# A change to a kernel

A Trainium2 kernel in Tile. Each change is traced through the code before it is run; then its result is given, and at the end why.

## The inputs

From the reference program:

~~~python
D_MODEL = 1024
BATCH = 1
SEQ = 2048
DEPTH = 1
D_MIX = D_MODEL
HEAD_DIM = 64
N_Q_HEADS = 8
N_KV_HEADS = 2
Q_PER_KV = N_Q_HEADS // N_KV_HEADS
D_ATTN = N_Q_HEADS * HEAD_DIM
D_CONV = D_MIX - D_ATTN
CONV_WIDTH = 31
WINDOW = 128
BLOCK = 128
N_BUCKETS = 32
MAX_EXACT = N_BUCKETS // 2
MAX_DISTANCE = 128
D_FF = int(math.ceil(8 * D_MODEL / 3 / 256) * 256)
EPS = 1e-6
D_Q = N_Q_HEADS * HEAD_DIM
D_KV = N_KV_HEADS * HEAD_DIM
D_IN = D_Q + 2 * D_KV + 2 * D_CONV
kernel_name = "hymba_conformer_swa_sink_hybrid"
_drawn_inputs = setup_inputs
def setup_inputs(seed: int = 0) -> dict:
    key = jax.random.key(seed)
    ks = jax.random.split(key, 20)
    f = jnp.float32
    nrm = lambda k, shp, sc: jax.random.normal(k, shp, f) * sc
    gain = lambda k, n: 1.0 + 0.05 * jax.random.normal(k, (n,), f)
    return {
        "x": jax.random.normal(ks[0], (BATCH, SEQ, D_MODEL), f),
        "mix_pre_g": gain(ks[1], D_MODEL),
        "mix_post_g": gain(ks[2], D_MODEL),
        "ffn_pre_g": gain(ks[3], D_MODEL),
        "ffn_post_g": gain(ks[4], D_MODEL),
        "w_in": nrm(ks[5], (D_MODEL, D_IN), D_MODEL ** -0.5),
        "conv_dw": nrm(ks[6], (CONV_WIDTH, D_CONV), CONV_WIDTH ** -0.5),
        "conv_dw_b": nrm(ks[7], (D_CONV,), 0.02),
        "conv_ln_g": gain(ks[8], D_CONV),
        "conv_ln_b": nrm(ks[9], (D_CONV,), 0.02),
        "w_conv_pw": nrm(ks[10], (D_CONV, D_CONV), D_CONV ** -0.5),
        "attn_sinks": nrm(ks[11], (N_Q_HEADS,), 0.5),
        "rel_bias": nrm(ks[12], (N_BUCKETS, N_Q_HEADS), 0.5),
        "w_out": nrm(ks[13], (D_MIX, D_MODEL), D_MIX ** -0.5),
        "w_gate": nrm(ks[14], (D_MODEL, D_FF), D_MODEL ** -0.5),
        "w_up": nrm(ks[15], (D_MODEL, D_FF), D_MODEL ** -0.5),
        "w_down": nrm(ks[16], (D_FF, D_MODEL), D_FF ** -0.5),
    }
def setup_inputs(seed=0):
    import zlib
    import numpy as np
    out = dict(_drawn_inputs(seed))
    spreads = {}
    factors = {'conv_ln_b': 3.676, 'attn_sinks': 8.0}
    for name, (base, spread) in spreads.items():
        noise = np.random.default_rng([zlib.crc32(name.encode()), seed]).standard_normal(out[name].shape)
        drawn = base * np.exp(spread * noise) if base else spread * noise
        out[name] = __import__('jax').numpy.asarray(drawn.astype(out[name].dtype))
    for name, factor in factors.items():
        out[name] = (out[name] * factor).astype(out[name].dtype)
    return out
~~~

## The kernel

This version passes the check below. Parts that the changes do not touch are left out, as marked.

~~~python
import math
from contextlib import ExitStack, contextmanager
import numpy as np
import concourse.bacc as bacc
import concourse.bass as bass
import concourse.tile as tile
from concourse import bass_utils, mybir
from concourse._compat import with_exitstack
from concourse.masks import make_identity
F32 = mybir.dt.float32
F32R = mybir.dt.float32r
BF16 = mybir.dt.bfloat16
I8 = mybir.dt.int8
I32 = mybir.dt.int32
AF = mybir.ActivationFunctionType
ALU = mybir.AluOpType
PSUM = bass.MemoryType.PSUM
DRAM = bass.MemoryType.DRAM
S = 2048
D = 1024
DFF = 2816
P = 128
T = 512
NT = S // T
KC = D // P
NF = DFF // P
TAPS = 31
HALO = TAPS - 1
EPS = 1e-6
AHEAD_OF_ALL = 1 << 20
NEG = -1e30
@with_exitstack
def layer_kernel(ctx, tc, x, xT, cols, rows, sinks, relb, onehot, w_in, w_pw, w_out, w_gate, w_up, w_down, out):
    nc = tc.nc
    ctx.enter_context(nc.allow_non_contiguous_dma(reason="broadcast and skewed constant loads"))
    cst = ctx.enter_context(tc.tile_pool(name="cst", bufs=1))
    sb = ctx.enter_context(tc.tile_pool(name="sb", bufs=1))
    ps = ctx.enter_context(tc.tile_pool(name="ps", bufs=1, space=PSUM))
    dr = ctx.enter_context(tc.tile_pool(name="dr", bufs=1, space=DRAM))
    uid = [0]
    lab = ["X0"]
    def nm(s):
        uid[0] += 1
        return f"{s}@{lab[0]}_{uid[0]}"
    BUFS = dict(x=4, p=4, wx=1, gb=2, hl=8, ql=4, chl=5, mid=4, mb=2, fa=4, at=2, fc=3, glu=2, yt=1, raw=2, w=6, vd=2)
    def t_(tag, shape, dt=F32):
        return sb.tile(list(shape), dt, tag=tag, name=nm(tag), bufs=BUFS[tag])
    def f4(tag, shape=(P, D)):
        return t_(tag, shape)
    def f2(tag, shape=(P, T)):
        return t_(tag, shape)
    def hl(tag):
        return t_(tag, (P, 2, T), F32R)
    def sm(n, dt=F32):
        kind = "A" if lab[0][0] == "G" else lab[0][0]
        return sb.tile([P, 8], dt, tag="sm" + kind, name=nm("sm"), bufs={"C": 8, "W": 4}.get(kind, 16))[:, 0:n]
    def bank(tag, bufs):
        return ps.tile([P, T], F32, tag=tag, name=nm(tag), bufs=bufs)
    mm = lambda: bank("mm", 4)
    tr = lambda: bank("tr", 3)
    ct = lambda: bank("ct", 1)
    act = nc.scalar.activation
    paced = [False]
    pace = {"main": None, "tied": None}
    def dve(op):
        def emit(*args, **kw):
            r = op(*args, **kw)
            if not paced[0]:
                pace["main"] = r.ins
            elif pace["main"] is not None and pace["main"] is not pace["tied"]:
                tc.add_manual_dep(
                    r.ins,
                    pace["main"].name,
                    mybir.DependencyInfo(mybir.DependencyClass.NoSync, mybir.DependencyReason.DATA),
                    reason="conv taps keep pace with the projections",
                )
                pace["tied"] = pace["main"]
            return r
        return emit
    stt = dve(nc.vector.scalar_tensor_tensor)
    vtt = dve(nc.vector.tensor_tensor)
    vts = dve(nc.vector.tensor_scalar)
    ptt = nc.gpsimd.tensor_tensor
    inlane = [False]
    lead_pe = [None]
    def mat(*args, **kw):
        r = nc.tensor.matmul(*args, **kw)
        if not inlane[0]:
            lead_pe[0] = r
        return r
    @contextmanager
    def first_of_all():
        p0 = tc.cur_priority
        tc.cur_priority = p0 - AHEAD_OF_ALL
        yield
        tc.cur_priority = p0
    readers = [None] * 3
    def read_by(r):
        readers.append(r)
    def behind(r, others):
        for x in others:
            if x is not None:
                tc.add_manual_dep(
                    r.ins,
                    x.ins.name,
                    mybir.DependencyInfo(mybir.DependencyClass.Sync, mybir.DependencyReason.DATA),
                    reason="banks are free",
                )
    def tied(r):
        if lead_pe[0] is not None and lead_pe[0] is not r:
            after_first(lead_pe[0], r)
        return r
    later = []
    def defer(n, emit):
        later.append([n, emit])
    def run_later():
        for item in later:
            item[0] -= 1
        while later and later[0][0] <= 0:
            later.pop(0)[1]()
    def split_w(raw, tag, low=None, made=False, on_pool=True):
        w = tag if not isinstance(tag, str) else hl(tag)
        if made:
            nc.sync.dma_start(w[:, 1].bitcast(F32), low)
        act(w[:, 0], raw, AF.Copy)
        if not made:
            (ptt if on_pool else vtt)(w[:, 1], raw, w[:, 0].bitcast(F32), ALU.subtract)
            if low is not None:
                (nc.gpsimd if on_pool or lab[0][0] == "W" else nc.sync).dma_start(low, w[:, 1].bitcast(F32))
        return w
    def weight(src, low, made, raw=None, on_pool=True):
        if raw is None:
            raw = t_("raw", (P, 2, T))
            nc.sync.dma_start(raw, src)
        return [split_w(raw[:, n], "w", low[n], made, on_pool) for n in range(2)]
    def kweight(u, made, raw=None):
        hs = weight(w_in[u].rearrange("p (a b) -> p a b", a=2), lo_in[u], made, raw, u < TAPS0)
        return [(hs[k // 4][:, 0, (k % 4) * P : (k % 4 + 1) * P], hs[k // 4][:, 1, (k % 4) * P : (k % 4 + 1) * P]) for k in range(KC)]
    def rsqrt(ssq, n, mean_over, beside_taps=True):
        v = sm(n)
        y = sm(n)
        t = sm(n)
        vts(v, ssq, 1.0 / mean_over, EPS, ALU.mult, ALU.add)
        vts(y.bitcast(I32), v.bitcast(I32), 1, None, ALU.logical_shift_right)
        vts(y.bitcast(I32), y.bitcast(I32), -1, 0x5F3759DF, ALU.mult, ALU.add)
        for _ in range(3):
            if beside_taps:
                ptt(t, y, y, ALU.mult)
                ptt(t, t, v, ALU.mult)
                nc.gpsimd.tensor_scalar(t, t, -0.5, 1.5, ALU.mult, ALU.add)
                ptt(y, t, y, ALU.mult)
            else:
                vtt(t, y, y, ALU.mult)
                stt(t, v, -0.5, t, ALU.mult, ALU.mult)
                stt(y, t, 1.5, y, ALU.add, ALU.mult)
        return y
    def rsqrt_one(a, b):
        v, y, w, vs = (sm(1) for _ in range(4))
        stt(v, a, EPS, b, ALU.add, ALU.add)
        vts(y.bitcast(I32), v.bitcast(I32), 1, None, ALU.logical_shift_right)
        vts(y.bitcast(I32), y.bitcast(I32), -1, 0x5F3759DF, ALU.mult, ALU.add)
        vts(vs, v, -(2.0**-13), None, ALU.mult)
        for f, d in ((v, -3.0), (v, -12.0), (vs, 3 * 2.0**-5)):
            stt(w, y, f, y, ALU.mult, ALU.mult)
            stt(y, w, d, y, ALU.add, ALU.mult)
        return y
    def after_first(first, r):
        tc.add_manual_dep(
            r.ins,
            first.ins.name,
            mybir.DependencyInfo(mybir.DependencyClass.NoSync, mybir.DependencyReason.DATA),
            reason="order",
        )
    def three(o, pairs, first=True, last=True):
        n = 3 * len(pairs)
        i = 0
        for (sh, sl), (mh, ml) in pairs:
            for a, b in ((sh, mh), (sh, ml), (sl, mh)):
                mat(o, a, b, start=first and i == 0, stop=last and i == n - 1)
                i += 1
    lo_in = dr.tile([2 * KC - 2, 2, P, T], F32, name="lo_in")
    lo_out = dr.tile([2, KC, P, T], F32, name="lo_out")
    ident = cst.tile([P, P], F32, name="ident")
    make_identity(nc, ident)
    NCOL = cols.shape[1]
    colt = cst.tile([P, NCOL], F32, name="colt")
    nc.sync.dma_start(colt, cols)
    w0 = t_("raw", (P, 2, T))
    x0 = []
    for i in range(4):
        xt = f4("x", (P, 2, T))
        for j in range(2):
            if i == 0:
                nc.sync.dma_start(w0[:, j], w_in[0, :, j * T : (j + 1) * T])
            nc.sync.dma_start(xt[:, j], xT[2 * i + j, :, 0:T])
        x0.append(xt)
    ones = cst.tile([P, 1], F32, name="ones")
# ... lines 198 to 206 left out
    lnh = cst.tile([P, 8], F32, name="lnh")
    vts(lnh, colt[:, 20:28], 0.5, None, ALU.mult)
    snk = cst.tile([P, 8], F32, name="snk")
    nc.sync.dma_start(snk, sinks.partition_broadcast(P))
    nsnk = cst.tile([P, 8], F32, name="nsnk")
    vts(nsnk, snk, -1.0, None, ALU.mult)
    mixT = dr.tile([KC, P, S], F32, name="mixT")
    h_scr = dr.tile([S, D], F32, name="h_scr")
    w_join = dr.tile([4, P, D], F32, name="w_join")
    neg = cst.tile([P, 1], F32, name="neg")
    nc.vector.memset(neg, NEG)
    upper = cst.tile([P, P], I8, name="upper")
# ... lines 219 to 222 left out
    kz = cst.tile([P, 2, P + T], F32R, name="kz")
    nc.gpsimd.memset(kz[:, :, 0:P].bitcast(F32), 0.0)
    junk = cst.tile([P, D], BF16, name="junk")
    vtok = cst.tile([P, 5, P], F32, name="vtok")
    glu_scr = dr.tile([4, P, S], F32, name="glu_scr")
    hn_scr = dr.tile([S, D], F32, name="hn_scr")
    y_scr = dr.tile([4, P, S], F32, name="y_scr")
    qs = {}
    started = set()
    def load_x(t):
        lab[0] = f"A{t}"
        xs = []
        for i in range(4):
            xt = f4("x", (P, 2, T))
            nc.sync.dma_start(xt, xT[2 * i : 2 * i + 2, :, t * T : (t + 1) * T].rearrange("c p t -> p c t"))
            xs.append(xt)
        started.add(f"x{t}")
        return [xs]
    rn = {}
    def row_norms(ts, tag):
        lab[0] = f"A{ts[0]}"
        n = 4 * len(ts)
        ssq = sm(n)
        for i in range(n):
            xt = f4(tag)
            r0 = ts[0] * T + i * P
            nc.sync.dma_start(xt, x[r0 : r0 + P])
            act(junk, xt, AF.Square, accum_out=ssq[:, i : i + 1])
        r = rsqrt(ssq, n, D)
        for j, t in enumerate(ts):
            rn[t] = r[:, 4 * j : 4 * j + 4]
    def sum_squares(t, xs):
        lab[0] = f"A{t}"
        acc = f2("gb")
        for i in range(4):
            sq = f4("wx", (P, 2, T))
            act(sq, xs[i], AF.Square)
            for j in range(2):
                if i == 0 and j == 0:
                    continue
                vtt(acc, sq[:, 0] if i == 0 else acc, sq[:, j], ALU.add)
        return acc
    def norm_x(t, xs, acc):
# ... lines 266 to 269 left out
        else:
            o = bank_of()
            for s in range(4):
                mat(o[:, s : s + 1], acc[:, s * P : (s + 1) * P], ones, start=True, stop=True)
            r = rsqrt(o[:, 0:4], 4, D, False)
        dg = f2("gb")
        for s in range(4):
            vts(dg[:, s * P : (s + 1) * P], ident, 0.0, r[:, s : s + 1], ALU.mult, ALU.add)
# ... lines 278 to 280 left out
        for s in range(4):
            nc.tensor.transpose(o[:, s * P : (s + 1) * P], dg[:, s * P : (s + 1) * P], ident)
        rb = f2("gb")
        act(rb, o, AF.Copy)
        yield rb
    def split_x(t, xs, rb, ks):
        lab[0] = f"A{t}"
        hn = []
        for k in ks:
            xk = xs[k // 2][:, k % 2]
            hk = hl(TGA[t][k])
            if rb is None:
                act(hk[:, 0], xk, AF.Copy, scale=g_pre[:, k : k + 1])
                stt(hk[:, 1], xk, g_pre[:, k : k + 1], hk[:, 0].bitcast(F32), ALU.mult, ALU.subtract)
            else:
                stt(xk, xk, g_pre[:, k : k + 1], rb, ALU.mult, ALU.mult)
                act(hk[:, 0], xk, AF.Copy)
                vtt(hk[:, 1], xk, hk[:, 0].bitcast(F32), ALU.subtract)
            hn.append(hk)
        return hn
    def stage_a(t, hn, before_kv, hooks, post=None):
        L = f"A{t}"
# ... lines 303 to 305 left out
        def proj(u):
            w = kweight(u, t > 0, raw0.pop() if raw0 else None)
            o = mm()
            for k in range(KC):
                three(o, [(w[k], (hn[k][:, 0], hn[k][:, 1]))], k == 0, k == KC - 1)
                for _ in range(FILL[k] if t == u == 0 else 0):
                    mat(warm[:, 0:P], ident, ident, start=True, stop=True)
            return o
        def step(u):
            if u in hooks:
                hooks[u]()
            lab[0] = L
        def glu(c, og, oa):
            lab[0] = L
            th = f2("fa")
            if post:
                vtt(th, og, rb, ALU.mult)
# ... lines 323 to 325 left out
            if oa is None:
                oa = yield th
            g = f2("fa")
            stt(g, th, 1.0, oa, ALU.add, ALU.mult)
            if post:
                (ptt if 2 * c < TAPS0 else vtt)(g, g, rb, ALU.mult)
            nc.sync.dma_start(glu_scr[c, :, t * T : (t + 1) * T], g)
            started.add(f"g{t}{c}")
            yield
        for c in range(4):
# ... lines 336 to 344 left out
            if post and c == 1:
                rb = next(post)
                next(glu(0, *late))
            half = glu(c, og, None)
            next(half)
            yield 5.2
# ... lines 351 to 359 left out
        if post:
            kt = f2("fa")
            vtt(kt, ok, rb, ALU.mult)
            ok = kt
        act(kz[:, 0, P:], ok, AF.Copy)
        vtt(kz[:, 1, P:], ok, kz[:, 0, P:].bitcast(F32), ALU.subtract)
        yield 5.2
        step(8)
        ov = proj(9)
        vt = f2("fa")
        if post:
            vtt(vt, ov, rb, ALU.mult)
# ... lines 372 to 376 left out
        for i in range(4):
            oq = proj(10 + i)
            if i == 0:
# ... lines 380 to 384 left out
                nc.vector.tensor_copy(vtok[:, 1:5].rearrange("p a b -> p (a b)"), pv)
            qi = hl("ql")
            if post:
                qt = f2("fa")
                stt(qt, oq, 0.125, rb, ALU.mult, ALU.mult)
                act(qi[:, 0], qt, AF.Copy)
                vtt(qi[:, 1], qt, qi[:, 0].bitcast(F32), ALU.subtract)
            else:
                act(qi[:, 0], oq, AF.Copy, scale=0.125)
                stt(qi[:, 1], oq, 0.125, qi[:, 0].bitcast(F32), ALU.mult, ALU.subtract)
            q.append(qi)
            yield 5.2
            step(10 + i)
        qs[t] = q
    def stage_b(t):
        L = f"B{t}"
# ... lines 401 to 411 left out
                def score(j, n, a, k, g):
                    sl = slice(64 * g, 64 * g + 64)
                    return mat(os[g][:, j], q[2 * ip + j][sl, a, tok], kz[sl, k, win], start=n == 0, stop=n == 2)
# ... lines 415 to 451 left out
        def back(b):
# ... lines 453 to 455 left out
            if not first:
                lab[0] = L
                vd = t_("vd", (P, P))
                vtt(vd, vtok[:, b], vtok[:, b + 1], ALU.subtract)
            for g in range(2):
                lab[0] = L
                hs = slice(4 * g, 4 * g + 4)
                vtt(pr[:, hs], pr[:, hs], rd[:, hs].unsqueeze(2).to_broadcast([P, 4, P]), ALU.mult)
                pg = f4("p", (P, 2, T))
                o = tr()
# ... lines 466 to 485 left out
            def weigh(kb, g):
                sl = slice(64 * g, 64 * g + 64)
                return mat(o[sl], vtok[:, b + 1, sl] if kb else vd[:, sl], pt[g][:, kb], start=kb == kbs[0], stop=kb == kbs[-1])
            lead = weigh(*todo[0])
            with first_of_all():
                for step in todo[1:]:
                    after_first(lead, weigh(*step))
            at = f2("at")
            read_by(act(at, o, AF.Copy))
            c0 = t * T + b * P
            nc.scalar.dma_start(
                mixT[0:4, :, c0 : c0 + P].rearrange("c p t -> p c t"), at.rearrange("p (c t) -> p c t", c=4)
            )
            yield 1.8
# ... lines 500 to 507 left out
    def conv_in(t, c):
        g = t_("glu", (P, 576))[:, 0 : HALO + T]
        if t == 0:
            nc.vector.memset(g[:, 0:HALO], 0.0)
            nc.sync.dma_start(g[:, HALO:], glu_scr[c, :, 0:T])
        else:
            nc.sync.dma_start(g, glu_scr[c, :, t * T - HALO : (t + 1) * T])
        y = f2("fc")
        vts(y, g[:, 0:T], dwh[:, c, 0:1], dwb[:, c : c + 1], ALU.mult, ALU.add)
        return g, y
    def turner(yt, ycs):
        def turn(c):
            b = ct()
            for s in range(4):
                nc.tensor.transpose(b[:, s * P : (s + 1) * P], ycs[c][:, s * P : (s + 1) * P], ident)
            act(yt[:, :, c * P : (c + 1) * P], b.rearrange("p (s c) -> p s c", c=P), AF.Copy)
        return turn
    def stage_taps(t):
        L = f"C{t}"
# ... lines 527 to 537 left out
    def stage_tail(t):
        L = f"C{t}"
        lab[0] = L
        yt = t_("yt", (P, 4, 4 * P))
        ycs = []
        turn = turner(yt, ycs)
        for c in range(4):
            lab[0] = L
            y = f2("fc")
            nc.sync.dma_start(y, y_scr[c, :, t * T : (t + 1) * T])
            ycs.append(y)
# ... lines 549 to 551 left out
    def conv_tail(t, yt):
        L = f"C{t}"
# ... lines 554 to 579 left out
    def spare_tile():
        if not spare:
            spare.append(t_("mb", (P, 2, T)))
        return spare[0]
    def stage_join():
# ... lines 585 to 588 left out
        def load(i):
            if i < len(srcs):
                lab[0] = "J0"
                raws[i] = spare_tile() if i % 2 else f4("wx", (P, 2, T))
                nc.sync.dma_start(raws[i], srcs[i])
# ... lines 594 to 604 left out
        for mp in range(2):
            lab[0] = "J0"
            pair_ = t_("yt", (P, 2, 2, T), F32R)
            left = [split_w(raws[4 + mp][:, m], pair_[:, m], on_pool=False).rearrange("p a (k c) -> p a k c", c=P) for m in range(2)]
            yield 2
            for m in range(2):
                for n in range(2):
                    lab[0] = "J0"
                    o = ct()
                    three(o, [((left[m][:, 0, k], left[m][:, 1, k]), (right[2 * k + n][:, 0], right[2 * k + n][:, 1])) for k in range(4)])
                    z = f2("fa")
                    act(z, o, AF.Copy, scale=0.5)
                    nc.scalar.dma_start(w_join[2 * mp + m, :, n * T : (n + 1) * T], z)
# ... lines 618 to 620 left out
    def stage_x():
        lab[0] = "X0"
        rel = cst.tile([32, 8], F32, name="rel")
        nc.sync.dma_start(rel, relb)
        oh = f2("fa", (P, 2 * P))
        nc.sync.dma_start(oh[0:32], onehot)
        pb = tr()
        mat(pb[0:8, 0 : 2 * P], rel, oh[0:32], start=True, stop=True)
        bs = f2("fa", (P, 2 * P))
        nc.vector.tensor_copy(bs[0:8], pb[0:8, 0 : 2 * P])
        b_scr = dr.tile([8, 2 * P], F32, name="b_scr")
        nc.sync.dma_start(b_scr, bs[0:8])
        yield 8
        lab[0] = "X0"
        flip = f2("fa", (P, P))
        nc.gpsimd.memset(flip, 0.0)
        nc.gpsimd.affine_select(
            out=flip, in_=flip, compare_op=ALU.not_equal, fill=1.0, base=1 - P, pattern=[[1, P]], channel_multiplier=1
        )
        up = t_("mb", (P, 8, P))
        nc.sync.dma_start(up, bass.AP(tensor=b_scr.tensor, offset=b_scr.offset, ap=[[1, P], [2 * P, 8], [1, P]]))
        yield 8
        lab[0] = "X0"
        t = t_("mb", (P, 8, P))
        for n in range(2):
            o = tr()
# ... lines 647 to 650 left out
    def ss(s):
        return slice((s % 4) * P, (s % 4 + 1) * P)
    def block_half(acc, units, n, first, L, bank_of, s0=0):
        cs = slice(n * T, (n + 1) * T)
        for i in range(len(acc)):
            s = i + s0
            lab[0] = L
            o = bank_of()
            three(o, [((a[s // 4][:, 0, ss(s)], a[s // 4][:, 1, ss(s)]), (w[:, 0], w[:, 1])) for a, w in units])
            if first:
                act(acc[i][:, cs], o, AF.Copy)
            else:
                vtt(acc[i][:, cs], acc[i][:, cs], o, ALU.add)
            yield 0.65 * len(units)
    def load_gb(row):
        gb = []
        for n in range(2):
            t = f2("gb")
            nc.sync.dma_start(t, rows[row, n * T : (n + 1) * T].partition_broadcast(P))
            gb.append(t)
        return gb
    def post_scale(acc, gb, r):
        for n in range(2):
            cs = slice(n * T, (n + 1) * T)
            tied(stt(acc[:, cs], acc[:, cs], r, gb[n], ALU.mult, ALU.mult))
    def stage_w(w, spill, G, atag, htag, mtag, bank_of, norm=None):
        L = f"W{w}"
        lab[0] = L
        acc = [f4(atag) for _ in range(4)]
        def acts(gi, ms=None):
            aa = []
            for m in ms or load(gi):
                a = hl(htag)
                act(a[:, 0], m, AF.Copy)
                vtt(a[:, 1], m, a[:, 0].bitcast(F32), ALU.subtract)
                aa.append([a])
            return aa
        stage = spare_tile() if w == 1 else None
        def load(gi):
            ms = []
            for c in range(G * gi, G * gi + G):
                ms.append(stage[:, c % 2] if w == 1 else f2(mtag))
                nc.sync.dma_start(ms[-1], mixT[c, :, w * T : (w + 1) * T])
            return ms
        first = load(0)
        gb = load_gb(0) if w > 1 else None
        if w != 1:
            yield 5.0 if w == 0 else 8.0
            lab[0] = L
        nxt = acts(0, first)
        for gi in range(KC // G):
            aa = nxt
            for n in range(2):
# ... lines 704 to 711 left out
                src = w_out[2 * gi : 2 * gi + 2] if gi < 2 else w_join[2 * gi - 4 : 2 * gi - 2]
                ws = weight(src[:, :, n * T : (n + 1) * T].rearrange("c p t -> p c t"),
                            lo_out[n, 2 * gi : 2 * gi + 2], w > 0, on_pool=False)
                yield from block_half(acc, list(zip(aa, ws)), n, gi == 0, L, bank_of)
        tail = norm_w(w, spill, acc, mtag, gb)
        if norm:
            norm(tail)
        else:
            yield from tail
    def norm_w(w, spill, acc, mtag, gb):
        L = f"W{w}"
        lab[0] = L
        gb = gb or load_gb(0)
        ssq = sm(4)
        for s in range(4):
# ... lines 727 to 733 left out
        for s in range(4):
            lab[0] = L
            post_scale(acc[s], gb, r[:, s : s + 1])
            r0 = w * T + s * P
            if s == (2 if mtag == "fa" else 0):
                xt = f4("wx")
                nc.sync.dma_start(xt, x[r0 : r0 + P])
                vtt(acc[s], xt, acc[s], ALU.add)
            else:
                for n in range(2):
                    cs = slice(n * T, (n + 1) * T)
                    xt = f2(mtag if s == 1 or w > 1 else "fa")
                    nc.sync.dma_start(xt, x[r0 : r0 + P, cs])
                    vtt(acc[s][:, cs], xt, acc[s][:, cs], ALU.add)
# ... lines 748 to 762 left out
    def load_cols(w, k, tag):
        t = f2(tag, (P, 4, P))
        nc.sync.dma_start(t, hn_scr[w * T : (w + 1) * T, k * P : (k + 1) * P].rearrange("(s p) c -> p s c", p=P))
        return t
    def split_f(x, w):
        act(w[:, 0], x, AF.Copy)
        return w
    def lo(x, w, on_pool):
        (ptt if on_pool else vtt)(w[:, 1], x, w[:, 0].bitcast(F32), ALU.subtract)
    OPTAG = {
        0: dict(B11=["x"] * 4, B21=["hl"] * 4, T1=["mid", "mid", "mb", "mb"], T2=["ql"] * 4, T3=["p"] * 4,
                T4=["yt", "yt", "mid", "mid"], B22=["hl"] * 4),
        2: dict(B11=["ql"] * 4, B21=["mid"] * 4, T1=["hl"] * 4, T2=["hl"] * 4, T3=["x"] * 4,
                T4=["yt", "yt", "mb", "mb"], B22=["p"] * 4),
    }
    COLTAG = {0: ["fc", "at", "fc", "at"], 2: ["fc", "at", "fc", "at"]}
    def turned(w, k, bank_of, tag):
        c = load_cols(w, k, tag)
        b = bank_of()
        for s in range(4):
            nc.tensor.transpose(b[:, s * P : (s + 1) * P], c[:, s], ident)
        return b
    def op_tile(ws, ops, n, k, spare):
        tag = OPTAG[ws[0]][n][k]
        if tag == "yt":
            if "yt" not in spare:
                spare["yt"] = t_("yt", (P, 2, 2, T), F32R)
            w = spare["yt"][:, k]
        else:
            w = hl(tag)
        ops.setdefault(n, []).append(w)
        return w
    def stage_h_plain(ws, ops, n, off):
        L = f"H{ws[0]}"
        for k in range(4):
            lab[0] = L
            b = turned(ws[0], k + off, tr if ws[0] else ct, COLTAG[ws[0]][k] if ws[0] else "fa")
            u = f2("gb")
            act(u, b, AF.Copy, scale=g_ffn[:, k + off : k + off + 1])
            nc.scalar.dma_start(hT[ws[0] // 2][k + off], u)
            o = op_tile(ws, ops, n, k, {})
            act(o[:, 0], u, AF.Copy)
            lo(u, o, False)
            yield 2.0
    def stage_h_sums(ws, ops):
        L = f"H{ws[0]}"
        spare = {}
        for k in range(4):
            lab[0] = L
            ct_ = COLTAG[ws[0]]
            g1, g2 = g_ffn[:, k : k + 1], g_ffn[:, k + 4 : k + 5]
            own = t_("chl", (P, 2, T))
            nc.sync.dma_start(own, hT[ws[0] // 2][k :: 4].rearrange("j p t -> p j t"))
            own = own[:, 0], own[:, 1]
            b12 = turned(ws[1], k, tr, ct_[2])
            b22 = turned(ws[1], k + 4, tr, ct_[3])
            r = t_("chl", (P, 2, T))
            t = t_("chl", (P, 2, T))
            act(r[:, 1], b12, AF.Copy, scale=g1)
            b = op_tile(ws, ops, "B22", k, spare)
            act(b[:, 0], b22, AF.Copy, scale=g2)
            yield 1.5
            lab[0] = L
            stt(r[:, 0], b12, g1, own[0], ALU.mult, ALU.subtract)
            stt(t[:, 0], b22, g2, r[:, 0], ALU.mult, ALU.subtract)
            stt(r[:, 1], b22, g2, r[:, 1], ALU.mult, ALU.subtract)
            stt(b[:, 1], b22, g2, b[:, 0].bitcast(F32), ALU.mult, ALU.subtract)
            vtt(t[:, 1], own[1], t[:, 0], ALU.subtract)
            yield 3
            for n, x in (("T1", r[:, 0]), ("T2", t[:, 0]), ("T3", r[:, 1]), ("T4", t[:, 1])):
                lab[0] = L
                o = op_tile(ws, ops, n, k, spare)
                act(o[:, 0], x, AF.Copy)
                lo(x, o, False)
                yield 0.8
    STEPS = [("A", "A11", "B11"), ("C", "S1", "T1"), ("B", "S2", "T2"), ("A", "A12", "B21"),
             ("B", "S3", "T3"), ("C", "S4", "B22"), ("B", "A22", "T4")]
    MATS = [(src, pr) for pr in range(NF // 2) for src in (w_gate, w_up)]
    def product(o, w, op, first):
        n = 0
        for k in range(4):
            ks = slice(k * P, (k + 1) * P)
            for a, b in ((0, 0), (0, 1), (1, 0)):
                mat(o, w[:, a, ks], op[k][:, b], start=first and n == 0, stop=n == 11, skip_group_check=not first)
                n += 1
    def stage_pre(ws, ops, mid, keep):
        PRE, two = PRES[ws[0]], TWO[ws[0]]
        L = f"F{ws[0]}"
# ... lines 851 to 854 left out
        def load(q):
            if q < len(seq) and q % 2 == 0:
                lab[0] = L
                m, half = seq[q]
                raw = t_("raw", (P, 2, T))
                for j in range(2):
                    src, pr = MATS[m + j]
                    nc.sync.dma_start(raw[:, j], src[2 * pr][:, half * T : (half + 1) * T])
                    raws[q + j] = raw[:, j]
        def stored(q):
            return q == len(seq) or q < len(seq) and seq[q][1] and seq[q][0] < two
        def fetch(q):
            if stored(q):
                lab[0] = L
                kept[q] = f2("gb")
                nc.sync.dma_start(kept[q], keep[seq[q][0] if q < len(seq) else 0])
        def split(q):
            if q < len(seq):
                lab[0] = L
                raw = raws.pop(q)
                wops[q] = split_f(raw, hl("w"))
                lo(raw, wops[q], False)
        def seed(q):
            if q < len(seq) and stored(q):
                lab[0] = L
                seeded[seq[q][0]] = mm()
                act(seeded[seq[q][0]], kept.pop(q), AF.Copy)
# ... lines 882 to 885 left out
        for q, (m, half) in enumerate(seq):
# ... lines 887 to 899 left out
            if not half:
                u = f2("fa")
                act(u, o, AF.Copy)
                nc.scalar.dma_start(keep[m], u)
# ... lines 904 to 906 left out
            else:
                if MATS[m][0] is w_gate:
                    sg = f2("fa")
                    act(sg, o, AF.Silu)
                else:
                    vtt(sg, sg, o, ALU.mult)
                    nc.sync.dma_start(mid[0, MATS[m][1]], sg)
            yield 2.76
        early[ws[0]] = kept.pop(len(seq))
    early = {}
    def stage_p1(ws, ops, mid, keep):
        PRE = PRES[ws[0]]
        L = f"F{ws[0]}"
# ... lines 920 to 924 left out
        def loads(m):
            if m < len(MATS):
                lab[0] = L
                src, pr = MATS[m]
                r0 = t_("raw", (P, 2, T))
                nc.sync.dma_start(r0, src[2 * pr].rearrange("p (a b) -> p a b", a=2))
                r1 = t_("chl", (P, 2, T))
                nc.sync.dma_start(r1, src[2 * pr + 1].rearrange("p (a b) -> p a b", a=2))
                raws[m] = dict(A11=r0[:, 0], A12=r0[:, 1], A21=r1[:, 0], A22=r1[:, 1])
        def sums(m):
            if m < len(MATS):
                lab[0] = L
                r = raws[m]
                s12 = t_("chl", (P, 2, T))
                r["S1"], r["S2"] = s12[:, 0], s12[:, 1]
                vtt(r["S1"], r["A21"], r["A22"], ALU.add)
                vtt(r["S2"], r["S1"], r["A11"], ALU.subtract)
                s34 = t_("chl", (P, 2, T))
                r["S3"], r["S4"] = s34[:, 0], s34[:, 1]
                vtt(r["S3"], r["A11"], r["A21"], ALU.subtract)
                vtt(r["S4"], r["A12"], r["S2"], ALU.subtract)
        wops = {}
        kept = {}
        def split(q):
            if q < len(todo):
                m, j, i, n = todo[q]
                lab[0] = L
                wops[q] = split_f(raws[m][STEPS[i][1]], hl("w"))
                lo(raws[m][STEPS[i][1]], wops[q], ws[0] and i in POOL_LO)
        def fetch(m):
            if m < PRE:
                lab[0] = L
                kept[m] = f2("gb")
                nc.sync.dma_start(kept[m], keep[m])
        loads(0)
# ... lines 960 to 965 left out
        for q, (m, j, i, nst) in enumerate(todo):
# ... lines 967 to 973 left out
            if len(ops.get(bn, ())) < 4:
                lh.until(f"S{ws[0]}")
                lab[0] = L
            if j == 0:
                bk = {}
                if not gate:
                    blocks = {}
                    if pre:
                        blocks[3] = f2("fa")
                        nc.sync.dma_start(blocks[3], mid[0, pr])
                if pre:
                    bk["B"] = mm()
                    act(bk["B"], kept.pop(m), AF.Copy)
            first = which not in bk
            if first:
                bk[which] = mm()
            o = bk[which]
            product(o, wops.pop(q), ops[bn], first)
            if i == 0:
                bk["B"] = mm()
                act(bk["B"], o, AF.Copy)
            elif i == 1:
                y5 = f2("gb")
                act(y5, o, AF.Copy)
            elif i == 2:
                x2 = f2("at")
                act(x2, o, AF.Copy)
            else:
                v = {4: y5, 5: x2}.get(i, o)
                if v is not o:
                    vtt(v, v, o, ALU.add)
                if gate:
                    s = f2("fa")
                    act(s, v, AF.Silu)
                    sg[i] = s
                else:
                    s = sg.pop(i)
                    vtt(s, s, v, ALU.mult)
                    blocks[i] = s
                    if i in (3, 4, 6):
                        nc.sync.dma_start(mid[{3: 0, 4: 4, 6: 1}[i], pr], s)
                    if i == 5:
                        a11, a22, a21 = blocks[3], blocks[4], s
                        for to, o_, p_, op, q_ in ((5, a22, a21, ALU.add, a22), (3, a21, a11, ALU.subtract, a21),
                                                   (2, a11, a22, ALU.subtract, a11)):
                            (ptt if ws[0] else vtt)(o_, p_, q_, op)
                            defer(2, lambda a=mid[to, pr], o_=o_: tied(nc.sync.dma_start(a, o_)))
                    if i == 6:
                        (ptt if ws[0] else vtt)(s, s, blocks[3], ALU.subtract)
                        defer(2, lambda a=mid[6, pr], s=s: tied(nc.sync.dma_start(a, s)))
            if j == nst - 4:
                sums(m + 1)
            if j == 1:
                fetch(m + 1)
            if j == nst - 1:
                loads(m + 2)
            yield 2.76
        run_later()
        run_later()
    def stage_tsums(td):
        L = "G0"
        for pr in range(NF // 2):
            lab[0] = L
            wx = f4("wx", (P, 2, T))
            b = [wx[:, 0], wx[:, 1], f2("fc"), f2("fc")]
            for i, (f, n) in enumerate(((0, 0), (0, 1), (1, 0), (1, 1))):
                tied(nc.sync.dma_start(b[i], w_down[2 * pr + f, :, n * T : (n + 1) * T]))
            yield 5
            b11, b12, b21, b22 = b
            for to, o, p_, q_ in ((0, b11, b12, b11), (2, b12, b22, b12), (1, b22, b22, b11), (3, b21, b21, b22)):
                lab[0] = L
                vtt(o, p_, q_, ALU.subtract)
                nc.sync.dma_start(td[to, pr], o)
                yield 1
    def finish(L, gb, jobs, pool=True):
        lab[0] = L
        n_ = len(jobs)
        ssq = sm(4)
        for j, (rows_, halves) in enumerate(jobs):
            for n in range(2):
                act(junk[:, 0:T], halves[n], AF.Square, scale=D**-0.5, accum_out=ssq[:, 2 * n + j : 2 * n + j + 1])
                vtt(halves[n], halves[n], gb[n], ALU.mult)
            yield 2.0
            lab[0] = L
        vtt(ssq[:, 0:n_], ssq[:, 0:n_], ssq[:, 2 : 2 + n_], ALU.add)
        r = rsqrt(ssq[:, 0:n_], n_, 1, pool and L == "G0")
        for j, (rows_, halves) in enumerate(jobs):
            ht = f4("wx" if L == "G0" else "mid")
            nc.sync.dma_start(ht, h_scr[rows_])
            for n in range(2):
                cs = slice(n * T, (n + 1) * T)
                stt(halves[n], halves[n], r[:, j : j + 1], ht[:, cs], ALU.mult, ALU.add)
                nc.sync.dma_start(out[rows_, cs], halves[n])
            yield 2.0
            lab[0] = L
    def stage_p2(ws, am, td, last=False):
        L = f"G{ws[0]}"
# ... lines 1071 to 1075 left out
        def source(ty, pr):
            if ty in (0, 1, 6):
                n = ty == 6
                return w_down[2 * pr + (ty > 0), :, n * T : (n + 1) * T]
            return td[{2: 1, 3: 2, 4: 3, 5: 0}[ty], pr]
        def load(i):
            if i < len(steps):
                lab[0] = L
                ty, pr = steps[i]
                rawa[i] = f2("fc" if last else "at" if i < 2 else "fa")
                nc.sync.dma_start(rawa[i], am[ty, pr])
                if pr % 2 == 0:
                    rb = t_("raw" if last else "mb", (P, 2, T))
                    for j in range(min(2, npr - pr)):
                        nc.sync.dma_start(rb[:, j], source(ty, pr + j))
                        rawb[i + j] = rb[:, j]
        def split(i):
            if i < len(steps):
                lab[0] = L
                b = split_f(rawb[i], hl(("ql" if i >= len(steps) - 4 else "w") if last else "hl"))
                lo(rawb.pop(i), b, False)
                a = split_f(rawa[i], hl("hl"))
                lo(rawa.pop(i), a, False)
                opsd[i] = a, b
        def chain(i, b, start, stop):
            a, w = opsd[i]
            ah, al = a[:, 0, ss(b)], a[:, 1, ss(b)]
            for z, (p_, q_) in enumerate(((ah, w[:, 0]), (ah, w[:, 1]), (al, w[:, 0]))):
                mat(banks[b], p_, q_, start=start and z == 0, stop=stop and z == 2, skip_group_check=True)
        kept = {}
        def home(name, tag, b):
            if (name, b // 2) not in kept:
                kept[name, b // 2] = f4(tag, (P, 2, T))
            return kept[name, b // 2][:, b % 2]
        def copy(b, o, src):
            if b % 2:
                act(o, src, AF.Copy)
            else:
                nc.vector.tensor_copy(o, src)
        sse = sm(4) if last else None
        gbs = []
        def rows_of(b, odd):
            r0 = ws[odd] * T + b * P
            return slice(r0, r0 + P)
        def scale_even(h):
            for b in (2 * h, 2 * h + 1):
                lab[0] = L
                c = home("c11", "x", b)
                act(junk[:, 0:T], c, AF.Square, scale=D**-0.5, accum_out=sse[:, b : b + 1])
                ptt(c, c, gbs[0], ALU.mult)
                yield 4.0
        def after(ty, b):
# ... lines 1128 to 1138 left out
            elif ty == 3:
                vtt(home("p7", "x", b), o, home("x2", "p", b), ALU.subtract)
                if b == 3:
                    for n in range(2):
                        gbs.append(t_("glu", (P, 576))[:, 0:T])
                        nc.sync.dma_start(gbs[n], rows[1, n * T : (n + 1) * T].partition_broadcast(P))
                if b == 3 and last:
# ... lines 1146 to 1158 left out
            elif not last:
                copy(b, home("c12", "p", b), o)
                if b % 2:
                    lf.add(f"E{ws[0]}.{b}", finish(L, gbs, [
                        (rows_of(j, 0), (home("c11", "x", j), home("c12", "p", j))) for j in (b - 1, b)], False))
        LAST = 6 if last else 0
        nn = len(steps) - LAST
# ... lines 1166 to 1188 left out
        for b in range(4):
            hts.append(f4("chl"))
            nc.sync.dma_start(hts[b], h_scr[rows_of(b, 0)])
        for b in range(4):
            lab[0] = L
            for i in range(nn, len(steps)):
                chain(i, b, False, i == len(steps) - 1)
            ssq = sm(1)
            act(junk[:, 0:T], banks[b], AF.Square, scale=D**-0.5, accum_out=ssq)
            g = f2("fa")
            vtt(g, banks[b], gbs[1], ALU.mult)
            yield 0.69 * LAST
# ... lines 1201 to 1208 left out
    def since(lane, name, dt):
        return name in lane.done and clk[0] >= lane.done[name] + dt
    class Lane:
        def __init__(self, rate, lag):
            self.lag = lag
            self.rate = rate
            self.rates = {}
            self.items = []
            self.credit = 0.0
            self.done = {}
            self.hold = lambda: False
        def add(self, name, gen, needs=None):
            self.items.append((name, gen, needs))
        def pump(self, dt):
# ... lines 1223 to 1225 left out
            while self.items and self.credit > 0:
                name, gen, needs = self.items[0]
                self.rate = self.rates.get(name, self.rate)
                if needs and not needs():
                    self.credit = 0.0
                    return
                p0 = tc.cur_priority
                tc.cur_priority = p0 + self.lag
                paced[0] = self.lag > 0
                inlane[0] = True
                try:
                    c = next(gen)
                    self.credit = 0.0 if c is None else self.credit - c
                except StopIteration:
                    self.done[name] = clk[0]
                    self.items.pop(0)
                tc.cur_priority = p0
                paced[0] = False
                inlane[0] = False
        def until(self, name):
            while name not in self.done:
                assert self.items, name
                n, gen, needs = self.items[0]
                assert not needs or needs(), n
                was = inlane[0]
                inlane[0] = True
                for c in gen:
                    assert c is not None
                inlane[0] = was
                self.done[n] = clk[0]
                self.items.pop(0)
    RC0, RC1, RC2, RC3, RW0, RW, RB, LC = 0.7, 1.1, 0.4, 0.9, 1.7, 1.25, 0.8, 100
    TAPS0 = 6
    NWARM = 9
    FILL = (2, 2, 2, 2, 2, 1, 0, 0)
    CS = 10
    YC = 3
    YP = 1.5
    YL, YL2 = 12, 20
    RT = 0.36
    RP = 0.1
    NS = 12
    AHEAD = 3
    PRES = {0: 20, 2: 16}
    TWO = {0: 0, 2: 0}
    POOL_LO = (3, 6)
    PRE_S0, PRE_S2 = 22, 16
    H1, H2, H3, H4 = 0, 4, 7, 11
    NH = 24
    JL, JS = 10, 2
    lb = Lane(RB, 0)
    lc = Lane(RC0, LC)
    lw = Lane(RW0, 0)
    lf = Lane(1.2, 0)
    lh = Lane(1.2, 0)
    lt = Lane(RT, 0)
    ld = Lane(2.0, 0)
    lanes = [lb, lc, lw, ld, lf, lh, lt]
    lh.rates = {"N1": 1.2, "S0": 0.9, "H0": 1.2}
    lc.rates = {"T0": RC0, "T1": RC1, "T2": RC2, "T3": RP}
    lw.rates = {"W0": RW0, "C2": RW, "W2": RW, "C3": RW, "W3": RW}
    def run(gen):
        for c in gen:
            clk[0] += c
            for lane in lanes:
                lane.pump(c)
    def mark(gen, name):
        for c in gen:
            yield c
            started.add(name)
    lb.add("X", stage_x(), lambda: "x1" in started)
    lw.add("W0", stage_w(0, True, 2, "x", "hl", "fa", mm), lambda: "A3" in started and "J" in ld.done)
    TGA = [["hl"] * 8, ["mid"] * 4 + ["chl"] * 4, ["hl"] * 8, ["mid"] * 4 + ["hl"] * 4]
    xa = {}
    warm = mm()
    for _ in range(NWARM):
        mat(warm[:, 0:P], ident, ident, start=True, stop=True)
    hn_a = {0: split_x(0, x0, None, range(KC))}
    for t in range(NT):
        lc.add(f"T{t}", stage_taps(t))
    ld.add("J", stage_join(), lambda: "A2" in started)
    for t in range(2):
        ld.add(f"C{t}", stage_tail(t), lambda t=t: since(lc, f"T{t}", CS))
    for t in range(NT):
        hooks = {}
        if t + 1 < NT:
            def h1(t=t + 1):
                xa[t] = load_x(t)
            def h3(t=t + 1):
                xa[t][2] = next(xa[t][2])
            def h4(t=t + 1):
                hn_a[t] = split_x(t, xa[t][0], xa[t][2], range(4))
            def h5(t=t + 1):
                hn_a[t] += split_x(t, xa[t][0], xa[t][2], range(4, KC))
            def h0(t=t + 1):
                row_norms([t] if t == 1 else [2, 3], "p" if t == 1 else "hl")
            def h2(t=t + 1):
                xa[t] += [rn[t], norm_x(t, xa[t][0], rn[t])]
                next(xa[t][2])
# ... lines 1325 to 1336 left out
    mids = [dr.tile([7, NF // 2, P, T], F32, name=f"mids{i}") for i in range(2)]
    hT = [dr.tile([KC, P, T], F32, name=f"hT{i}") for i in range(2)]
    td = dr.tile([4, NF // 2, P, T], F32, name="td")
    keeps = [dr.tile([PRES[2 * i], P, T], F32, name=f"keeps{i}") for i in range(2)]
    ws, ops = (0, 1), {}
    for n, off in (("B11", 0), ("B21", 4)):
        lh.add(n + ".0", stage_h_plain(ws, ops, n, off), lambda: since(lw, "W0", NH))
    run(stage_w(1, True, 2, "mid", "hl", "at", mm, norm=lambda g: lh.add("N1", g)))
    lc.hold = lambda: "S0" not in lh.done
    lh.add("S0", stage_h_sums(ws, ops), lambda: f"P0.{PRE_S0}" in started and "B3" in lb.done)
# ... lines 1347 to 1352 left out
    ws, ops = (2, 3), {}
    lw.add("C2", stage_tail(2))
    lw.add("W2", stage_w(2, True, 2, "mid", "ql", "at", tr))
    lw.add("C3", stage_tail(3), lambda: since(lc, "T3", CS))
    lw.add("W3", stage_w(3, True, 2, "mid", "ql", "at", tr, norm=lambda g: lw.add("N3", g)))
    lw.add("B11.2", stage_h_plain(ws, ops, "B11", 0))
    run(stage_p2((0, 1), mids[0], td))
# ... lines 1360 to 1366 left out
def _bucket_onehot():
    d = np.arange(P)
    df = np.maximum(d, 1).astype(np.float32)
    large = 16 + (np.log(df / np.float32(16)) / np.float32(math.log(8)) * np.float32(16)).astype(np.int32)
    bucket = np.where(d < 16, d, np.minimum(large, 31))
    oh = np.zeros((32, 2 * P), np.float32)
    i = np.arange(2 * P - 1)
    oh[bucket[(P - 1 - i) % P], i] = 1.0
    return oh
def kernel(x, mix_pre_g, mix_post_g, ffn_pre_g, ffn_post_g, w_in, conv_dw, conv_dw_b,
# ... lines 1377 to 1391 left out
    units += [pair(i) for i in range(4)]
    wi = f(w_in)[:, np.concatenate(units)]
    def kblocks(w):
        n = w.shape[1] // P
        return cc(w.reshape(-1, P, n, P).transpose(2, 1, 0, 3).reshape(n, P, -1))
    wo = f(w_out)[np.concatenate([pair(i) for i in range(4)] + [np.arange(512, 1024)])]
    wp = kblocks(f(w_conv_pw).T)
    args = [
# ... lines 1400 to 1405 left out
        ("onehot", _bucket_onehot()),
        ("w_in", kblocks(wi)),
        ("w_pw", cc(wp)),
        ("w_out", cc(wo.reshape(KC, P, D))),
# ... lines 1410 to 1412 left out
    ]
    nc = bacc.Bacc("TRN2", target_bir_lowering=False, num_devices=1)
    aps = [nc.dram_tensor(n, a.shape, F32, kind="ExternalInput").ap() for n, a in args]
    out = nc.dram_tensor("out", (S, D), F32, kind="ExternalOutput").ap()
    with tile.TileContext(nc, schedule_with_timeline_sim=True) as tc:
        layer_kernel(tc, *aps, out)
    nc.finalize()
    res = bass_utils.run_bass_kernel_spmd(nc, [dict(args)], core_ids=[0])
    return res.results[0]["out"].reshape(1, S, D)
~~~

## The check

Each version is built for the chip and then run in the instruction-level simulator with its race detector on. The run must end, and the outputs must be finite and agree with the reference within bounds. A version can fail by a data race, a semaphore race, a deadlock, NaN or inf, wrong values, a read of memory that it has not written, or a refusal by the build. The simulator fills memory that was never written with NaN and refuses most reads of bytes that still belong to an earlier tile. Tile gives a tile its slot at its first write; tiles of one tag take their slots in the order in which the code first writes them, while other ready work may be reordered; a deadlock over slots is found when the kernel is built.

## Change 1, to the kernel above

~~~diff
--- before.py
+++ after.py
@@ -42,7 +42,7 @@
     def nm(s):
         uid[0] += 1
         return f"{s}@{lab[0]}_{uid[0]}"
-    BUFS = dict(x=4, p=4, wx=1, gb=2, hl=8, ql=4, chl=5, mid=4, mb=2, fa=4, at=2, fc=3, glu=2, yt=1, raw=2, w=6, vd=2)
+    BUFS = dict(x=4, p=4, wx=1, gb=2, hl=8, ql=4, chl=5, mid=4, mb=2, fa=4, at=2, fc=4, glu=2, yt=1, raw=2, w=6, vd=2)
     def t_(tag, shape, dt=F32):
         return sb.tile(list(shape), dt, tag=tag, name=nm(tag), bufs=BUFS[tag])
     def f4(tag, shape=(P, D)):
~~~

### Trace

1. The diff has one hunk, in `BUFS`: `fc=3` becomes `fc=4`. It touches the SBUF tag "fc" of pool `sb` only. Every "fc" tile is `f2`, shape (128, 512) fp32, or `f2(tag, (P, 4, P))`, which has the same bytes: 2048 per partition. No PSUM bank, DRAM tile, index, matmul flag or explicit dependency changes.

2. Who takes "fc" slots? In the printed lines: `conv_in` (`y = f2("fc")`), `stage_tail` (four `y = f2("fc")` loads of `y_scr`), `stage_tsums` (`f2("fc"), f2("fc")`), `COLTAG` loads, and `rawa[i] = f2("fc" if last ...)`. With three slots, the fourth tile of `stage_tail` takes the slot of c = 0 after its last reader. With four, it takes a fresh one. Each tile of these printed users is written by a DMA or by `vts` before it is read. Tile generates the release waits for any slot count, so the rotation itself exposes no stale read.

3. Could an extra slot cause a circular wait? The order of first writes inside "fc" is unchanged, and each request now has one more slot to draw on. The release requirement on this tag only loosens. A changed schedule elsewhere is possible, but the printed lines show no new wait. The question matters only if the pools fit.

4. Does the memory fit? All pools are entered through `ctx.enter_context` at the top and live for the whole kernel, so `sb` and `cst` add up. The limit on trn2 is about 224 KiB active less the 16 KiB descriptor scratch; the Trainium skill (SBUF — State Buffer) gives about 208 KiB usable, taken here as about 212,800 bytes per partition.

5. The 4096-byte tags are x 4, p 4, wx 1, hl 8, ql 4, chl 5, mid 4, mb 2, raw 2 and w 6. That makes 40 slots, or 163840 bytes. `hl` is (P, 2, T) F32R, which is 2·512·4 = 4096, and `f4` is also 4096.

6. The 2048-byte tags before the change are gb 2, fa 4, at 2 and fc 3: 11 slots, 22528 bytes. After it they are 12 slots, 24576 bytes. Next, glu is 2·576·4 = 4608, yt is 4·512·4 = 8192 for its one slot, and vd is 2·512 = 1024.

7. The `sb` sum without "sm" after the change is 163840 + 24576 + 4608 + 8192 + 1024 = 202240. Before it, the sum is 200192.

8. The large `cst` tiles are `ident` 512, `kz` 2·640·4 = 5120, `junk` 1024·2 = 2048 and `vtok` 5·128·4 = 2560, together 10240. The running total is 212480 after the change, leaving about 350 bytes. Before the change it leaves about 2,400.

9. The small tiles come next. "smA" holds 16 slots of 8·4 = 32 bytes, which is 512, and it is reached by `row_norms` under label "A". That alone brings the total to 212992, just past the limit. "smW" adds 4·32 = 128 (`ssq = sm(4)` in `norm_w`). `colt` has at least 28 columns, since `colt[:, 20:28]` is read, so at least 112. `lnh`, `snk`, `nsnk` and `rel` add 32 each, 128 in total. `upper` is 128 int8 bytes, 128. That is 496 more, hence at least 213488, over by at least 496 before `ones`, `neg`, the "smC" slots, any "smB" slots or any padding is counted.

10. Does the same count contradict the passing version? It gives 213488 − 2048 = 211440 there, with about 1,400 bytes left. "smC" at 8·32 = 256 and a possible "smB" at 512 would take it to 212208, plus some tap columns in `colt`. That still fits, so the sum agrees with a passing base that is nearly full. Lines 198 to 206 and 219 to 222, which may hold more constants, are left out; they could only raise the total.

11. Could slots be shared across tags to save the 2048 bytes? Each tag has its own `bufs` slots, sized to its largest tile, and `fc` is named with an explicit `bufs=BUFS[tag]`. No pool is closed between phases. Nothing printed shortens a reservation.

12. Weighing: the extra rotation slot is harmless to ordering and values, but its 2048 bytes per partition push the printed allocations past about 208 KiB. This is met on every schedule, at allocation, before any simulation. The forecast is a refusal by the build for lack of SBUF space.

Verdict before the run: the build refuses it (chance of passing: 4 in 100).

### Result

The version was refused by the build.

~~~text
ValueError: Not enough space for pool "sb" with 198.875 kb per partition, max_allocated=0 in MemoryType.SB. There was 196.9375 kb per partition left
  Pool allocated at kernel.py:37
  line 1418, in kernel: layer_kernel(tc, *aps, out)
~~~

## Trying a fix

Step 9 found it. The message's 198.875 kb is the whole of pool "sb", and 196.9375 kb is what "cst" leaves: 1.9375 kb short, almost all of fc's added 2 kb. A repair must free 1984 bytes; one "w" slot frees 4096 and keeps `fc=4`.

~~~diff
--- before.py
+++ after.py
@@ -43,5 +43,5 @@
         uid[0] += 1
         return f"{s}@{lab[0]}_{uid[0]}"
-    BUFS = dict(x=4, p=4, wx=1, gb=2, hl=8, ql=4, chl=5, mid=4, mb=2, fa=4, at=2, fc=4, glu=2, yt=1, raw=2, w=6, vd=2)
+    BUFS = dict(x=4, p=4, wx=1, gb=2, hl=8, ql=4, chl=5, mid=4, mb=2, fa=4, at=2, fc=4, glu=2, yt=1, raw=2, w=5, vd=2)
     def t_(tag, shape, dt=F32):
         return sb.tile(list(shape), dt, tag=tag, name=nm(tag), bufs=BUFS[tag])
~~~

Pool "sb" falls to 194.875 kb, below the 196.9375 kb left. The risk is a slot deadlock on "w". `kweight` and `weight` need two tiles at once, and the product stages likely hold three or four with `AHEAD = 3`. Five then still serve them, and every tile is released by its own matmuls. Left-out lookahead lines, or a left-out user of "w", could hold more, so the chance is good but not certain. Chance of passing: 76 in 100.

The patched version passed the check.

The run confirms that the slot taken from "w" cures the space fault with `fc=4` kept; the patched version was not run on a chip. It gives up one operand tile of possible overlap in weight splitting. The forecast guessed at left-out lookahead lines; this run met no deadlock. Its "every tile is released by its own matmuls" is false: where `split_w` stores the low half, that DMA reads the tile too.

## Why change 1 failed

The deciding rule is that a pool reserves `bufs` slots per tag, each sized to the tag's largest tile, and the sum must fit in what the earlier pool leaves. The reservation comes from Tile and the actual room from the message. Before the change only 64 spare bytes protected `BUFS`. The patched version lowers `sb` to 199552 bytes and leaves 2112 free.

On a chip. The build refuses this version, so no program exists and nothing reaches a chip.

The trace in hindsight. The forecast was right, and by the right cause. Steps 7 to 9 decided it. If the limit is 212992 bytes, the message implies 214976 wanted, so the lower bound of 496 over was sound; the real excess is 1984.

Step 2's account of the fourth `stage_tail` tile, which "takes the slot of c = 0" with three slots and "a fresh one" with four, is unsupported, since `conv_in` tiles share the tag and `stage_taps` is left out. The message's `sb` size leaves 1408 bytes for "sm", or 44 slots of 32: 8 for "C", 4 for "W" and two kinds of 16. So a second kind stands beside "smA", though its letter is not settled. Any left-out constants are settled only in total, as part of the roughly 11,200 bytes that `cst` takes if the limit is about 208 KiB.

Step 12 judged the extra slot harmless to ordering and values. The patched version keeps `fc=4` and passed, which agrees with that in a version that also has one "w" slot fewer.

To carry over. When a change raises a tag's `bufs` or its largest tile in an SBUF pool, add the slots of every tag in bytes over all the SBUF pools open at the same time, small tiles included, and compare the sum with the usable 208 KiB per partition.
